# A change to a kernel

A Trainium2 kernel in Tile. Each change is traced through the code before it is run; then its result is given, and at the end why.

## The inputs

From the reference program:

~~~python
D_MODEL = 1024
BATCH = 1
SEQ = 256
DEPTH = 2
N_A_LAYERS = (DEPTH + 1) // 2
N_B_LAYERS = DEPTH - N_A_LAYERS
HEAD_DIM = 64
MEM_HEADS = 4
MEM_WIDTH = MEM_HEADS * HEAD_DIM
PRIMARY_WIDTH = D_MODEL - MEM_WIDTH
B_HEADS = PRIMARY_WIDTH // HEAD_DIM
CONV_CH = PRIMARY_WIDTH
CONV_WIDTH = 31
D_FF = 256 * ((8 * D_MODEL // 3 + 255) // 256)
MOBA_BLOCK = 256
MOBA_TOPK = 3
Q_CHUNK = 16
ROPE_THETA = 500000.0
ROPE_DIM = HEAD_DIM // 4
EPS = 1e-6
kernel_name = 'conformer_conv_moba_yoco_hybrid'
_drawn_inputs = setup_inputs
def setup_inputs(seed: int = 0) -> dict:
    key = jax.random.key(seed)
    it = iter(jax.random.split(key, 64))
    def w(shape, fan_in):
        return jax.random.normal(next(it), shape, jnp.float32) * fan_in ** -0.5
    def gain(shape):
        return 1.0 + 0.01 * jax.random.normal(next(it), shape, jnp.float32)
    def bias(shape):
        return 0.01 * jax.random.normal(next(it), shape, jnp.float32)
    x = jax.random.normal(next(it), (BATCH, SEQ, D_MODEL), jnp.float32)
    mem = jax.random.normal(next(it), (BATCH, 256, D_MODEL), jnp.float32)
    offsets = jax.random.randint(next(it), (BATCH, 1), 0, 8192, dtype=jnp.int32)
    positions = (offsets + jnp.arange(SEQ, dtype=jnp.int32)[None, :]).astype(jnp.int32)
    return {
        'x': x, 'mem': mem, 'positions': positions,
        'ffn1_norm_g': gain((DEPTH, D_MODEL)),
        'ffn1_w_gate': w((DEPTH, D_MODEL, D_FF), D_MODEL),
        'ffn1_w_up': w((DEPTH, D_MODEL, D_FF), D_MODEL),
        'ffn1_w_down': w((DEPTH, D_FF, D_MODEL), D_FF),
        'mix_norm_g': gain((DEPTH, D_MODEL)),
        'mem_norm_g': gain((DEPTH, D_MODEL)),
        'w_mem_kv': w((DEPTH, D_MODEL, 2 * MEM_WIDTH), D_MODEL),
        'mem_q_norm_g': gain((DEPTH, HEAD_DIM)),
        'mem_k_norm_g': gain((DEPTH, HEAD_DIM)),
        'w_o': w((DEPTH, PRIMARY_WIDTH + MEM_WIDTH, D_MODEL), PRIMARY_WIDTH + MEM_WIDTH),
        'ffn2_norm_g': gain((DEPTH, D_MODEL)),
        'ffn2_w_gate': w((DEPTH, D_MODEL, D_FF), D_MODEL),
        'ffn2_w_up': w((DEPTH, D_MODEL, D_FF), D_MODEL),
        'ffn2_w_down': w((DEPTH, D_FF, D_MODEL), D_FF),
        'a_w_in': w((N_A_LAYERS, D_MODEL, 2 * CONV_CH + MEM_WIDTH), D_MODEL),
        'a_dw_kernel': w((N_A_LAYERS, CONV_WIDTH, 1, CONV_CH), CONV_WIDTH),
        'a_dw_bias': bias((N_A_LAYERS, CONV_CH)),
        'a_ln_g': gain((N_A_LAYERS, CONV_CH)),
        'a_ln_b': bias((N_A_LAYERS, CONV_CH)),
        'kv_norm_g': gain((D_MODEL,)),
        'w_kv': w((D_MODEL, 2 * PRIMARY_WIDTH), D_MODEL),
        'k_norm_g': gain((HEAD_DIM,)),
        'b_w_in': w((N_B_LAYERS, D_MODEL, PRIMARY_WIDTH + MEM_WIDTH), D_MODEL),
        'b_q_norm_g': gain((N_B_LAYERS, HEAD_DIM)),
    }
def setup_inputs(seed=0):
    import zlib
    import numpy as np
    out = dict(_drawn_inputs(seed))
    spreads = {}
    factors = {'ffn1_norm_g': 8.0,
     'mix_norm_g': 8.0,
     'mem_norm_g': 8.0,
     'mem_q_norm_g': 8.0,
     'mem_k_norm_g': 8.0,
     'ffn2_norm_g': 8.0,
     'a_dw_bias': 35.936,
     'a_ln_g': 64.0,
     'a_ln_b': 64.0,
     'kv_norm_g': 34.272,
     'k_norm_g': 35.813,
     'b_q_norm_g': 38.359}
    for name, (base, spread) in spreads.items():
        noise = np.random.default_rng([zlib.crc32(name.encode()), seed]).standard_normal(out[name].shape)
        drawn = base * np.exp(spread * noise) if base else spread * noise
        out[name] = __import__('jax').numpy.asarray(drawn.astype(out[name].dtype))
    for name, factor in factors.items():
        out[name] = (out[name] * factor).astype(out[name].dtype)
    return out
~~~

## The kernel

This version passes the check below. Parts that the changes do not touch are left out, as marked.

~~~python
from contextlib import ExitStack
import numpy as np
import concourse.bass as bass
import concourse.tile as tile
from concourse import mybir
from concourse._compat import with_exitstack
F32 = mybir.dt.float32
F32R = mybir.dt.float32r
BF16 = mybir.dt.bfloat16
I32 = mybir.dt.int32
AF = mybir.ActivationFunctionType
ALU = mybir.AluOpType
AX = mybir.AxisListType
P = 128
DM = 1024
KD = DM // P
SEQ = 256
NT = SEQ // P
DFF = 2816
KF = DFF // P
HD = 64
MEM_HEADS = 4
MW = MEM_HEADS * HD
PW = DM - MW
BH = PW // HD
NPAIR = BH // 2
CC = PW // P
TAPS = 31
PAD = TAPS - 1
ROT = 16
HALF = ROT // 2
EPS = 1e-6
SCALE = HD ** -0.5
CH = 2048
HC = 1024
NB = 2 * MW
WARM = 13
MASKED = 1e30
GROUP = 512
REST = PW - GROUP
FREQS = P // 2
BLOCK = P - PAD
BLOCKS = (SEQ + BLOCK - 1) // BLOCK
WINDOWS = ((0, 0), (0, 1), (1, 1), (1, 2))
D_SPEC = 0
D_FWD = HC
D_INV = D_FWD + len(WINDOWS) * P
ND = D_INV + BLOCK
TERMS = 3 * 32
MEM_AT = 9
WIDE = HC + 64
# ... lines 52 to 71 stand in the diff
X_PIECES = [slice(0, 1), slice(1, 2), slice(2, 3), slice(3, 4), slice(4, 6), slice(6, 8)]
QUARTERS = [slice(i * CH // 4, (i + 1) * CH // 4) for i in range(4)]
HALVES = [slice(0, HC), slice(HC, CH)]
# ... lines 75 to 82 stand in the diff
    "0x1.72ba420000000p-10", "0x1.1f91f00000000p-12", "0x1.be21880000000p-15", "0x1.5a0f4e0000000p-17")]
TWO_PI = 6.283185307179586
PI_1 = 6.28125
PI_2 = 0.0019340515136718750
PI_3 = TWO_PI - PI_1 - PI_2
ROUND = 12582912.0
V_FFN1, V_MIX, V_MEM, V_FFN2, V_KV = 0, 16, 32, 48, 64
V_CB = 72
V_LG = V_CB + CC
V_LB = V_LG + CC
V_QG = V_LB + CC
NV = V_QG + 2
G_MQ, G_MK, G_K, G_Q = 0, 1, 3, 4
NG = 5
C_ID, C_MASK, C_FREQ = 0, P, 2 * P
NCONST = 2 * P + HALF
@with_exitstack
def tile_kernel(ctx: ExitStack, tc: tile.TileContext, w, xT, memT, pos, vec, hg, const, spec, out):
    nc = tc.nc
    cp = ctx.enter_context(tc.tile_pool(name="cp", bufs=1))
# ... lines 103 to 109 left out
    cst = cp.tile([P, NCONST], F32, name="cst")
# ... lines 111 to 118 left out
    ident = cst[:, C_ID:C_ID + P]
# ... lines 120 to 122 left out
    for i in range(WARM):
        nc.tensor.matmul(pw[:, :2 * P], busy, busy[:, None, :].to_broadcast([P, 2, P]), start=True, stop=True)
# ... lines 125 to 127 left out
    state = {"chunk": 0, "half": 0, "raw": None, "order": "", "last": {}, "between": None, "made": [], "opens": None}
# ... lines 129 to 171 left out
    dve, act, gps = Ordered(nc.vector, "V"), Ordered(nc.scalar, "A"), Ordered(nc.gpsimd, "G")
    def A(i):
        return in_order("A", i)
    def V(i):
        return in_order("V", i)
# ... lines 177 to 184 left out
    def mmul(*a, **k):
        return in_order("P", nc.tensor.matmul(*a, **k))
    def transp(*a, **k):
        i = in_order("P", nc.tensor.transpose(*a, **k))
# ... lines 189 to 201 left out
    def half_hi():
# ... lines 203 to 206 left out
        at = slice(TOKEN_AT.get(n, 0), TOKEN_AT.get(n, 0) + HC)
        wh = wp.tile([P, WIDE], F32R, name=f"wh{n}_{h}", tag="wh", bufs=4)[:, at]
        wl = wp.tile([P, WIDE], F32R, name=f"wl{n}_{h}", tag="wl", bufs=4)[:, at]
# ... lines 210 to 212 left out
        def hi(s):
            state["act"] = act.activation(wh[:, s], raw[:, s], AF.Copy)
            return state["act"]
        def lo(s):
# ... lines 217 to 221 left out
        return wh, wl, parts, hi, lo
    def make(n):
        for _ in range(n):
            wh, wl, parts, hi, lo = half_hi()
            for s in parts:
                hi(s)
                lo(s)
# ... lines 229 to 244 left out
    def mm3(o, wt, y, k, first, last, **kw):
        h, l = wt
        i = mmul(o, h, by_turns(y[:, k, 0]), start=first, stop=False, **kw)
        mmul(o, h, by_turns(y[:, k, 1]), start=False, stop=False, **kw)
        mmul(o, l, by_turns(y[:, k, 0]), start=False, stop=last, **kw)
        return i
    def mm2(o, wt, y, k, first, last, turn=None):
        h, l = wt
        a = mmul(o, h, y[:, k].rearrange("p a (b s) -> p a s b", b=2), start=first, stop=False)
# ... lines 254 to 257 left out
        b = mmul(o[:, :SEQ], l, by_turns(y[:, k, 0]), start=False, stop=last)
# ... lines 259 to 263 left out
    def both_halves(name, o, tag):
# ... lines 265 to 267 left out
        dve.tensor_tensor(rows2(a), spread(o[:, :SEQ]), rows2(c), op=ALU.add)
        return a
    def mm3_tok(o, wh, wl, y, t, k, c, first, last):
        s = slice(t * P, (t + 1) * P)
        mmul(o, y[:, k, 0, s], by_turns(wh[:, c]), start=first, stop=False)
        mmul(o, y[:, k, 0, s], by_turns(wl[:, c]), start=False, stop=False)
        mmul(o, y[:, k, 1, s], by_turns(wh[:, c]), start=False, stop=last)
# ... lines 275 to 287 left out
    def square_sum(name, acc, src, first, adder=gps):
        if first:
            act.activation(acc, src, AF.Square)
        else:
            sq = tp.tile([P, SEQ], F32, name=name, tag="sq")
            act.activation(sq, src, AF.Square)
            adder.tensor_tensor(acc, acc, sq, op=ALU.add)
    def mean_cols(name, acc):
        pr = psum(name + "p", "aux", 2)
        for i in range(NT):
            mmul(pr[:, i:i + 1], acc[:, i * P:(i + 1) * P], onec, start=True, stop=True)
        v = tp.tile([P, NT], F32, name=name + "v", tag="rv")
        state["stat"] = dve.tensor_scalar(v, pr[:, :NT], EPS, None, op0=ALU.add)
# ... lines 301 to 310 left out
    def bcast_rows(name, r):
        pb = psum(name + "p", "aux", 2)
        for i in range(NT):
            transp(pb[:, i * P:(i + 1) * P], r[:, i:i + 1].to_broadcast([P, P]), ident)
# ... lines 315 to 320 left out
    def ffn(name, y, acc, nexts, store=False, quick=False, hook=None, after=None, hook_down=None, r=None, plan=None,
# ... lines 322 to 328 left out
        rb = None if r is None else bcast_rows(name + "nb", r)
# ... lines 330 to 333 left out
        def rows():
            norm["rb"] = bcast_rows(name + "nb", norm["r"])
# ... lines 336 to 354 left out
        for j in range(KF):
# ... lines 356 to 359 left out
            if first and j == 0:
# ... lines 361 to 366 left out
                behind(nc.scalar.dma_start(cst, const), state["act"])
                behind(nc.scalar.dma_start(vt[:, :V_CB], vec[:, :V_CB]), state["act"])
                sq = cp.tile([P, KD, SEQ], F32, name="sq0", tag="kv")
# ... lines 370 to 374 left out
                while n > 1:
                    n //= 2
                    add = dve.tensor_tensor(acc if n == 1 else sq[:, :n].rearrange("p k s -> p (k s)"),
                                                  sq[:, :n].rearrange("p k s -> p (k s)"),
                                                  sq[:, n:2 * n].rearrange("p k s -> p (k s)"), op=ALU.add)
                    if n == KD // 2:
                        behind(add, state["dve"])
# ... lines 382 to 385 left out
            else:
                at = ("sc", 2) if first and j == 2 else ()
                pg, pu = psum(f"{name}g{j}", *at), psum(f"{name}u{j}", *at)
# ... lines 389 to 423 left out
        for m in range(KD):
# ... lines 425 to 434 left out
            if store:
                dve.tensor_tensor(rows2(x[:, m]), spread(po[:, :SEQ]), rows2(x[:, m]), op=ALU.add)
                if both_sums:
                    c = tp.tile([P, SEQ], F32, name=f"{name}d{m}c", tag="cvq")
                    act.activation(rows2(c), spread(po[:, SEQ:]), AF.Copy)
                    dve.tensor_tensor(x[:, m], x[:, m], c, op=ALU.add)
# ... lines 441 to 448 left out
            dve.tensor_tensor(x[:, m], d, x[:, m], op=ALU.add)
# ... lines 450 to 457 left out
    def heads_norm(name, t, n):
# ... lines 459 to 461 left out
        dve.tensor_reduce(ms[:, :n], sq[:, :n * HD].rearrange("p (h d) -> p h d", d=HD), axis=AX.X, op=ALU.add)
        return ms
    def rope(name, q, cos, sin, a=None, b=None, on=lambda i: i):
# ... lines 465 to 468 left out
        def heads(table):
            return table[:, :, None, :].to_broadcast([P, n, h, table.shape[2]])
# ... lines 471 to 473 left out
        on(dve.tensor_tensor(q[:, :, :, :ROT], a, b, op=ALU.add))
    def gain_b(g, n):
        return gt[:, None, g * HD:(g + 1) * HD].to_broadcast([P, n, HD])
    def to_heads_T(name, src, dst, pair0, t, tag="aux", scale=1.0):
        pp = psum(name, tag, 2)
        for i in range(2):
            transp(pp[:, i * P:(i + 1) * P], src[:, i * P:(i + 1) * P], ident)
# ... lines 481 to 495 left out
    def keys(name, r, g, dst, pair0, rot, defer=None, gq=None, tag="aux"):
# ... lines 497 to 503 left out
        def normed(t, tt):
            ms = heads_norm(f"{name}s{t}", tt, 4)
            v = tp.tile([P, 4], F32, name=f"{name}v{t}", tag="hv")
            dve.tensor_scalar(v, ms, 1.0 / HD, EPS, op0=ALU.mult, op1=ALU.add)
# ... lines 508 to 510 left out
            dve.tensor_tensor(t3, t3, rk[:, :, None].to_broadcast([P, 4, HD]), op=ALU.mult)
            gps.tensor_tensor(t3, t3, gain_b(g, 4), op=ALU.mult)
            if rot:
                rope(f"{name}o{t}", t3[:, None], cosT[:, t:t + 1], sinT[:, t:t + 1])
# ... lines 515 to 518 left out
            else:
                defer.append(turn)
        use.taken_out, use.normed = taken_out, normed
        return use
    def values(name, r, dst, col0):
        def use(t, o):
            act.activation(dst[:, t, col0:col0 + MW], o, AF.Copy, scale=r[:, t:t + 1])
        return use
    def attend_pair(name, qT, kT, v, vcol0, pair, causal, tag, done, pr, pT, o_tag=("mm", 4), pp_tag="aux"):
        hs = [slice(e * HD, (e + 1) * HD) for e in range(2)]
        S = [psum(f"{name}s{e}", tag, 2) for e in range(2)]
        spans = ((0, P), (P, 3 * P)) if causal else ((0, SEQ), (SEQ, 2 * SEQ))
        width = spans[1][1]
        opened = []
        for t, (lo, hi) in enumerate(spans):
            for e in range(2):
                i = mmul(S[e][:, lo:hi], qT[hs[e], pair, t * P:(t + 1) * P], kT[hs[e], pair, :hi - lo],
                         start=t == 0 or not causal, stop=not causal, skip_group_check=causal)
                if t:
                    behind(i, opened[e])
                opened.append(i)
        if causal:
            for e in range(2):
                mmul(S[e].rearrange("p (a b) -> p a b", b=2 * P)[:, :, :P], identb,
                     maskb[:, None, :].to_broadcast([P, 2, P]), start=False, stop=True, skip_group_check=True)
        yield
        nb = [tp.tile([P, NT], F32, name=f"{name}n{e}", tag="nb", bufs=4) for e in range(2)]
        for e in range(2):
            if causal:
                for t, (lo, hi) in enumerate(spans):
                    in_order("V", dve.tensor_reduce(nb[e][:, t:t + 1], S[e][:, lo:hi], axis=AX.X, op=ALU.min))
            else:
                in_order("V", dve.tensor_reduce(nb[e], S[e].rearrange("p (t k) -> p t k", t=NT), axis=AX.X,
                                                      op=ALU.min))
        yield
        sm = [tp.tile([P, NT], F32, name=f"{name}u{e}", tag="sm", bufs=4) for e in range(2)]
        for e in range(2):
            for t, (lo, hi) in enumerate(spans):
                state["func"] = in_order("A", act.activation(
                    pr[e][:, lo:hi], S[e][:, lo:hi], AF.Exp, bias=nb[e][:, t:t + 1], scale=-1.0,
                    accum_out=sm[e][:, t:t + 1]))
        yield
        for e in range(2):
            rs = tp.tile([P, NT], F32, name=f"{name}rs{e}", tag="rs", bufs=4)
            in_order("V", dve.reciprocal(rs, sm[e]))
            for t, (lo, hi) in enumerate(spans):
                in_order("V", dve.tensor_scalar(pr[e][:, lo:hi], pr[e][:, lo:hi], rs[:, t:t + 1], None,
# ... lines 566 to 568 left out
        if causal:
# ... lines 570 to 572 left out
        for e in range(2):
            for src, dst in blocks:
                transp(pp[e][:, dst:dst + P], pr[e][:, src:src + P], ident)
        yield
        in_order("A", act.activation(pT[0][:, :width], pp[0][:, :width], AF.Copy))
        if causal:
            in_order("A", act.activation(pT[1][:, :width], pp[1][:, :width], AF.Copy))
        else:
            in_order("V", dve.tensor_copy(pT[1][:, :width], pp[1][:, :width]))
# ... lines 582 to 584 left out
        for e in range(2):
            mmul(o[hs[e], :SEQ], v[:, 0, vc[e]], pT[e][:, :SEQ], start=True, stop=False)
        for e in range(2):
            if causal:
                mmul(o[hs[e], P:SEQ], v[:, 1, vc[e]], pT[e][:, SEQ:SEQ + P], start=False, stop=True)
            else:
                mmul(o[hs[e], :SEQ], v[:, 1, vc[e]], pT[e][:, SEQ:], start=False, stop=True)
# ... lines 592 to 595 left out
        for _ in range(n):
# ... lines 597 to 620 left out
    def out_end(m, o, ys, acc, g, name):
        dve.tensor_tensor(x[:, m], o, x[:, m], op=ALU.add)
# ... lines 623 to 626 left out
    for k in range(KD):
        h, l = scaled_split(y, x[:, k], k, None, k % 2 == 0)
        if k == 0:
            state["opens"] = l
            wh, wl, parts, hi, lo = half_hi()
            for s in W_PIECES[0][:2]:
                hi(s)
            lo(parts[0])
        elif k == 1:
            behind(h, state["act"])
            behind(l, state["dve"])
            state["lead"] = state["act"]
            hi(parts[1])
            lo(parts[1])
            state["made"].append((wh, wl))
    kv0 = []
    def prepare(j):
        if j == MEM_AT:
            my = mem_prep(0, y_tiles("my0"), range(KD))
            kv0.extend(mem_kv(0, my, rm))
        if j == 12:
            dve.tensor_copy(identb, ident)
            dve.tensor_copy(maskb, cst[:, C_MASK:C_MASK + P])
            for gn in (gt[:, G_MQ * HD:(G_MQ + 1) * HD], vt[:, V_QG:V_QG + 2]):
                dve.tensor_scalar(gn, gn, -1.0, None, op0=ALU.mult)
            for r in (0, HD):
                dve.memset(vt[r:r + ROT, V_QG + 1:V_QG + 2], -1.0)
        if j == 13:
            pm = psum("cbm", "aux", 2)
            mmul(pm[:, :CC], onem, vt[:, V_CB:V_CB + CC], start=True, stop=True)
            total = tp.tile([P, 1], F32, name="cbt", tag="cbt", bufs=1)
            dve.tensor_reduce(total, pm[:, :CC], axis=AX.X, op=ALU.add)
            dve.tensor_scalar(cb, vt[:, V_CB:V_CB + CC], total, None, op0=ALU.subtract)
            raw = dft[0][:, D_FWD:D_INV]
            act.activation(fwd[:, 0], raw, AF.Copy)
            dve.tensor_tensor(fwd[:, 1], raw, fwd[:, 0].bitcast(F32), op=ALU.subtract)
        if j == 14:
            posf = cp.tile([P, NT], F32, name="posf")
            dve.tensor_copy(posf, pt)
            ang = cp.tile([P, NT, HALF], F32, name="ang")
            for i in range(NT):
                dve.tensor_scalar(ang[:, i], cst[:, C_FREQ:C_FREQ + HALF], posf[:, i:i + 1], None, op0=ALU.mult)
            for shift, dst in ((0.25, cosT), (0.0, sinT)):
                kk = tp.tile([P, NT, HALF], F32, name="kk", tag="kk")
                dve.tensor_scalar(kk, ang, 1.0 / TWO_PI, shift, op0=ALU.mult, op1=ALU.add)
                dve.tensor_scalar(kk, kk, ROUND, ROUND, op0=ALU.add, op1=ALU.subtract)
                rr = tp.tile([P, NT, HALF], F32, name="rr", tag="rr")
                dve.scalar_tensor_tensor(rr, kk, -PI_1, ang, op0=ALU.mult, op1=ALU.add)
                dve.scalar_tensor_tensor(rr, kk, -PI_2, rr, op0=ALU.mult, op1=ALU.add)
                dve.scalar_tensor_tensor(rr, kk, -PI_3, rr, op0=ALU.mult, op1=ALU.add)
                if shift:
                    dve.tensor_scalar(rr, rr, TWO_PI / 4, None, op0=ALU.add)
# ... lines 679 to 682 left out
                else:
                    dve.tensor_scalar(dst[:, :, :HALF], dst[:, :, HALF:], -1.0, None, op0=ALU.mult)
            g = gt[:, G_Q * HD:G_Q * HD + ROT]
            dve.tensor_tensor(cosQ, cosT, g[:, None].to_broadcast([P, NT, ROT]), op=ALU.mult)
            for to, fr in ((slice(0, HALF), slice(HALF, ROT)), (slice(HALF, ROT), slice(0, HALF))):
                dve.tensor_tensor(sinQ[:, :, to], sinT[:, :, to], g[:, None, fr].to_broadcast([P, NT, HALF]),
                                        op=ALU.mult)
        if j == 5:
            nc.sync.dma_start(vt[:, V_CB:], vec[:, V_CB:])
            nc.sync.dma_start(pt, pos)
            nc.sync.dma_start(gt, hg)
            nc.sync.dma_start(mT, memT)
            dft.append(cp.tile([P, ND], F32, name="dft", tag="kv"))
            nc.sync.dma_start(dft[0], spec)
        if j != 8:
            return
        macc = tp.tile([P, SEQ], F32, name="macc", tag="macc", bufs=1)
        for k in range(KD):
            square_sum(f"mq{k}", macc, mT[:, k], k == 0)
        dve.tensor_copy(rm, rstd_cols("rm_", macc))
    identb = cp.tile([P, P], BF16, name="identb")
    maskb = cp.tile([P, P], BF16, name="maskb")
    cosT = cp.tile([P, NT, ROT], F32, name="cosT")
    sinT = cp.tile([P, NT, ROT], F32, name="sinT")
    cosQ = cp.tile([P, NT, ROT], F32, name="cosQ")
    sinQ = cp.tile([P, NT, ROT], F32, name="sinQ")
    rm = cp.tile([P, NT], F32, name="rm")
    dft = []
    cb = cp.tile([P, CC], F32, name="cb")
    fwd = cp.tile([P, 2, len(WINDOWS) * P], F32R, name="fwd")
    my1 = []
    def memory1(m):
        if not my1:
            my1.append(y_tiles("my1"))
        mem_prep(1, my1[0], (m,))
    (y,), acc = ffn("a", y, None, (V_MIX,), quick=True, hook=prepare, after=AF.Exp, hook_down=memory1,
                    plan={(3, "g", 0): "mean", (3, "u", 0): "rows"})
    hc = cp.tile([P, KF * 2 * SEQ], F32, name="hc", tag="hs")
    taken = [0]
    def place(*shape):
        n = int(np.prod(shape))
        taken[0] += n
# ... lines 725 to 753 left out
    def spectrum(wc):
        pa, pb, pc = psum("spa", "sc", 2), psum("spb", "sc", 2), psum("spc", "aux", 2)
        for i, o in enumerate((pa, pb)):
            mmul(o, wc[:TERMS, i * P:(i + 1) * P], wc[:TERMS, 2 * P:2 * P + GROUP], start=True, stop=True)
            mmul(pc[:, i * REST:(i + 1) * REST], wc[:TERMS, i * P:(i + 1) * P], wc[:TERMS, 2 * P + GROUP:], start=True,
# ... lines 759 to 776 left out
    def parts(t, hl, cols):
        hi, lo = hl
        n = cols.stop - cols.start
        s = slice(t * n, (t + 1) * n)
        act.activation(hi[:, s], tok[:, t, cols], AF.Copy)
        dve.tensor_tensor(lo[:, s], tok[:, t, cols], hi[:, s].bitcast(F32), op=ALU.subtract)
    def forward(hl, cols, outs):
        n = cols.stop - cols.start
        hi, lo = hl
        for b in range(BLOCKS):
            mine = [(i, t) for i, (t, bb) in enumerate(WINDOWS) if bb == b]
            for j, (i, t) in enumerate(mine):
                s, f = slice(t * n, (t + 1) * n), slice(i * P, (i + 1) * P)
                mmul(outs[b], fwd[:, 0, f], by_turns(hi[:, s]), start=j == 0, stop=False)
                mmul(outs[b], fwd[:, 0, f], by_turns(lo[:, s]), start=False, stop=False)
                mmul(outs[b], fwd[:, 1, f], by_turns(hi[:, s]), start=False, stop=j == len(mine) - 1)
# ... lines 793 to 801 left out
    def joined(cols, b):
        dve.scalar_tensor_tensor(prod[:, b, cols], prod[:, b, cols], 1.0, swap[:, b, cols], op0=ALU.mult, op1=ALU.add,
# ... lines 804 to 809 left out
    def center():
        dve.tensor_tensor(sums[:, 0], sums[:, 0], sums[:, 1], op=ALU.add)
        dve.tensor_scalar(sums[:, 0], sums[:, 0], -1.0 / PW, None, op0=ALU.mult)
    def centered(b):
        if b == 1:
            act.activation(prod[:, b], prod[:, b], AF.Identity, bias=sums[:, 0, b:b + 1])
        else:
            dve.tensor_scalar(prod[:, b], prod[:, b], sums[:, 0, b:b + 1], None, op0=ALU.add)
    def inverse(c, o):
        for b in range(BLOCKS):
            n = min(BLOCK, SEQ - b * BLOCK)
            mmul(o[:, b * BLOCK:b * BLOCK + n], prod[:, b, c * P:(c + 1) * P], inv[:, :n], start=True, stop=True)
        act.activation(sqs[:, c], o, AF.Square, bias=bias[c])
    def keep_cv(c, o):
        dve.tensor_scalar(cv[:, c], o, bias[c], None, op0=ALU.add)
# ... lines 825 to 842 left out
        for _ in range(n):
            next(head, None)
    def queries0(t):
        o = mq[t][:, :MW]
# ... lines 847 to 851 left out
        dve.tensor_scalar(v_, ms, rr["e"][:, t:t + 1], None, op0=ALU.add)
        c = tp.tile([P, 4], F32, name=f"mq0c{t}", tag="hr")
        gps.tensor_tensor(c, v_, mhalf[:, :4], op=ALU.pow)
        def scaled():
            dve.tensor_tensor(q3, q3, c[:, :, None].to_broadcast([P, 4, HD]), op=ALU.mult)
# ... lines 857 to 863 left out
    mq = [psum(f"mq0{t}") for t in range(NT)]
    head = columns("mq0", mq, MW)
# ... lines 866 to 876 left out
    for scaled, _ in q2:
# ... lines 878 to 882 left out
    for _, turn in q2:
# ... lines 884 to 900 left out
    for _ in range(2):
# ... lines 902 to 923 left out
    pr = [psum(f"cr{t}") for t in range(NT)]
    head = columns("cr", pr)
# ... lines 926 to 934 left out
    for t in range(NT):
        gate(t, pr[t][:, REST:], rest)
        glu(t, pr[t][:, :REST], rest)
# ... lines 938 to 955 left out
    whd, wld, whole, hi, lo = half_hi()
    hi(whole[0])
# ... lines 958 to 960 left out
    lo(whole[0])
# ... lines 962 to 965 left out
    def variance(c, first, last):
        for i in range(NT):
            mmul(pv[:, i:i + 1], sqs[:, c, i * P:(i + 1) * P], onel, start=first and i == 0, stop=last,
                 skip_group_check=True)
    for c in range(CC):
# ... lines 971 to 975 left out
        if 1 <= c < 3:
            gps.tensor_tensor(sqs[:, 0], sqs[:, 0], sqs[:, c], op=ALU.add)
    dve.tensor_tensor(sqs[:, CC - 2], sqs[:, CC - 2], sqs[:, CC - 1], op=ALU.add)
# ... lines 979 to 985 left out
    dve.tensor_scalar(vc, pv[:, :NT], EPS, None, op0=ALU.add)
# ... lines 987 to 991 left out
    for i in range(NT):
        transp(rlb[:, i * P:(i + 1) * P], rl[:, i:i + 1].to_broadcast([P, P]), ident)
# ... lines 994 to 1036 left out
    squares = cp.tile([P, KD, SEQ], F32, name="osq", tag="t8k")
    def out_y(m):
        scaled_split(ys, x[:, m], m, V_FFN2)
        act.activation(squares[:, m], x[:, m], AF.Square)
    def out_x(m, po):
        o = rows2(both_halves(f"oad{m}", po, "g")) if m < KD - 1 else spread(po[:, :SEQ])
        dve.tensor_tensor(rows2(x[:, m]), o, rows2(x[:, m]), op=ALU.add)
        if m == KD - 1:
            out_y(m - 1)
            wh, wl, (whole,), _, lo = ends[0]
            lo(whole)
# ... lines 1048 to 1072 left out
    def sum_squares():
        n = KD
        while n > 1:
            n //= 2
            dve.tensor_tensor(acc if n == 1 else squares[:, :n].rearrange("p k s -> p (k s)"),
                              squares[:, :n].rearrange("p k s -> p (k s)"),
                              squares[:, n:2 * n].rearrange("p k s -> p (k s)"), op=ALU.add)
# ... lines 1080 to 1092 left out
    (y,), acc = ffn("c", y, acc, (V_MIX + KD,), after=AF.Exp, r=rkv,
# ... lines 1094 to 1108 left out
    def step(name):
        def add(f):
            steps[name] = f
        return add
# ... lines 1113 to 1115 left out
    for i in range(20):
        @step(f"hi{i}")
        def _(i=i):
            halves[i] = half_hi()
            for s in halves[i][2]:
                j = A(halves[i][3](s))
            if i == 4:
                behind(j, state["ends"][0])
            if i >= 16:
                state["made"].append(halves[i][:2])
        @step(f"lo{i}")
        def _(i=i):
            for s in halves[i][2]:
                j = V(halves[i][4](s))
            if i == 3:
                behind(j, state["ends"][1])
    eps = place(NT)
    @step("rq")
    def _():
        steps["rq_sum"] = psum("rqp", "aux", 2)
        for t in range(NT):
            mmul(steps["rq_sum"][:, t:t + 1], acc[:, t * P:(t + 1) * P], onec, start=True, stop=True)
    @step("re")
    def _():
        V(dve.tensor_scalar(eps, steps["rq_sum"][:, :NT], EPS, HD * EPS, op0=ALU.add, op1=ALU.mult))
    def queries1(name, u, units, turned):
# ... lines 1142 to 1144 left out
        at = {}
        for j in range(4):
            for t in range(NT):
                @step(f"{name}.{j}{t}")
                def _(j=j, t=t):
                    if j == 0:
                        at[t] = psum(f"{name}J{t}")
                    wh, wl = halves[4 * u + j][:2]
                    for i in range(2):
                        k = 2 * j + i
                        mm3_tok(at[t], wh, wl, y, t, k, slice(i * 2 * MW, (i + 1) * 2 * MW), k == 0, k == KD - 1)
        for t in range(NT):
            def o3(t):
                return at[t].rearrange("p (h d) -> p h d", d=HD)
            @step(f"{name}.sq{t}")
            def _(t=t):
                A(act.activation(sq[:, t], o3(t), AF.Square))
            @step(f"{name}.rd{t}")
            def _(t=t):
                V(dve.tensor_reduce(ms[:, t], sq[:, t], axis=AX.X, op=ALU.add))
                V(dve.tensor_scalar(ms[:, t], ms[:, t], eps[:, t:t + 1], None, op0=ALU.add))
            @step(f"{name}.pw{t}")
            def _(t=t):
                G(gps.tensor_tensor(c[:, t], ms[:, t], mhalf[:, :n], op=ALU.pow))
            @step(f"{name}.sc{t}")
            def _(t=t):
                V(dve.tensor_tensor(q[:, t], o3(t), c[:, t, :, None].to_broadcast([P, n, HD]), op=ALU.mult))
        own = q[:, :, turned]
        ra, rb_ = (place(NT, own.shape[2], ROT) for _ in range(2))
        @step(f"{name}.rope")
        def _():
            rope(name, own, cosQ, sinQ, ra, rb_, V)
        for h0, (unit, pair0) in zip((0, 4), units):
            @step(f"{unit}.T")
            def _(unit=unit, h0=h0):
                at[unit] = psum(f"{unit}T", "aux", 2)
                for i in range(2):
                    for t in range(NT):
                        transp(at[unit][:, (i * NT + t) * P:(i * NT + t + 1) * P],
                               q[:, t, h0 + 2 * i:h0 + 2 * i + 2].rearrange("p h d -> p (h d)"), ident)
            @step(f"{unit}.ev")
            def _(unit=unit, pair0=pair0):
                A(act.activation(qT[:, pair0:pair0 + 2].rearrange("p a s -> p (a s)"), at[unit], AF.Copy))
    prs = [[place(2 * SEQ) for _ in range(2)] for _ in range(2)]
    pTs2 = [[place(2 * SEQ) for _ in range(2)] for _ in range(2)]
    def heads_pair(name, p, qT, kT, v, pair, causal, kc):
        pTs = pTs2[p % 2]
        hs = [slice(e * HD, (e + 1) * HD) for e in range(2)]
        vc = [slice(pair * P + e * HD, pair * P + (e + 1) * HD) for e in range(2)]
        spans = ((0, P), (P, 3 * P)) if causal else ((0, SEQ), (SEQ, 2 * SEQ))
        width = spans[1][1]
        nb, sm, rs = ([place(NT) for _ in range(2)] for _ in range(3))
        pr = prs[p % 2]
        at = {}
        @step(f"{name}.S")
        def _():
            S = at["S"] = [psum(f"{name}s{e}", *(("mm", 4) if p % 2 else ("sc", 2))) for e in range(2)]
            opened = []
            for t, (lo, hi) in enumerate(spans):
                for e in range(2):
                    i = mmul(S[e][:, lo:hi], qT[hs[e], pair, t * P:(t + 1) * P], kT[hs[e], pair, :hi - lo],
                             start=t == 0 or not causal, stop=not causal, skip_group_check=causal)
                    if t:
                        behind(i, opened[e])
                    opened.append(i)
        if causal:
            @step(f"{name}.K")
            def _():
                S = at["S"]
                for e in range(2):
                    mmul(S[e].rearrange("p (a b) -> p a b", b=2 * P)[:, :, :P], identb,
                         maskb[:, None, :].to_broadcast([P, 2, P]), start=False, stop=True, skip_group_check=True)
        for e in range(2):
            @step(f"{name}.mn{e}")
            def _(e=e):
                S = at["S"][e]
                if causal:
                    for t, (lo, hi) in enumerate(spans):
                        V(dve.tensor_reduce(nb[e][:, t:t + 1], S[:, lo:hi], axis=AX.X, op=ALU.min))
                else:
                    V(dve.tensor_reduce(nb[e], S.rearrange("p (t k) -> p t k", t=NT), axis=AX.X, op=ALU.min))
            @step(f"{name}.ex{e}")
            def _(e=e):
                for t, (lo, hi) in enumerate(spans):
                    state["func"] = A(act.activation(pr[e][:, lo:hi], at["S"][e][:, lo:hi], AF.Exp,
                                                           bias=nb[e][:, t:t + 1], scale=-1.0,
                                                           accum_out=sm[e][:, t:t + 1]))
            def divide(e, on, keep):
                for t, (lo, hi) in enumerate(spans):
                    keep(on.tensor_scalar(pr[e][:, lo:hi], pr[e][:, lo:hi], rs[e][:, t:t + 1], None, op0=ALU.mult))
            @step(f"{name}.rc{e}")
            def _(e=e):
                V(dve.reciprocal(rs[e], sm[e]))
            @step(f"{name}.nm{e}")
            def _(e=e):
                if (name, e) in ON_POOL:
                    divide(e, gps, lambda i: i)
                else:
                    divide(e, dve, lambda i: i)
            @step(f"{name}.tr{e}")
            def _(e=e):
                at[e] = psum(f"{name}pp{e}", "aux", 2)
                if causal:
                    blocks = ((0, 0), (P, P), (2 * P, 2 * P))
                else:
                    blocks = ((0, 0), (P, 2 * P), (2 * P, P), (3 * P, 3 * P))
                for a, b in blocks:
                    transp(at[e][:, b:b + P], pr[e][:, a:a + P], ident)
            @step(f"{name}.ev{e}")
            def _(e=e):
                if (name, e) not in ON_VECTOR:
                    A(act.activation(pTs[e][:, :width], at[e][:, :width], AF.Copy))
                else:
                    V(dve.tensor_copy(pTs[e][:, :width], at[e][:, :width]))
        @step(f"{name}.o")
        def _():
            o = at["o"] = psum(f"{name}o", *(("aux", 2) if kc in (CC - 2, CC - 1) else ()))
            for e in range(2):
                mmul(o[hs[e], :SEQ], v[:, 0, vc[e]], pTs[e][:, :SEQ], start=True, stop=False)
            for e in range(2):
                if causal:
                    mmul(o[hs[e], P:SEQ], v[:, 1, vc[e]], pTs[e][:, SEQ:SEQ + P], start=False, stop=True)
                else:
                    mmul(o[hs[e], :SEQ], v[:, 1, vc[e]], pTs[e][:, SEQ:], start=False, stop=True)
        @step(f"{name}.hi")
        def _():
            A(act.activation(cat[:, kc, 0], at["o"][:, :SEQ], AF.Copy))
        @step(f"{name}.lo")
        def _():
            V(dve.tensor_tensor(cat[:, kc, 1], at["o"][:, :SEQ], cat[:, kc, 0].bitcast(F32), op=ALU.subtract))
    @step("tab")
    def _():
        A(act.activation(warm, onec, AF.Silu))
    sums = new_acc("obacc")
    squares = place(KD, SEQ)
    seen = []
    def output(mp):
        at = {}
        def product(h, i):
            wh, wl = halves[8 + 4 * h + mp][:2]
            for j, k in enumerate(OUT_KS[4 * h:4 * h + 4]):
                s = slice((i * 4 + j) * P, (i * 4 + j + 1) * P)
                opens = h == 0 and j == 0
                first = mm3(at["o"][:, i * SEQ:(i + 1) * SEQ], (wh[:, s], wl[:, s]), cat, k, opens and i == 0,
                            h == 1 and j == 3, skip_group_check=True)
                if opens and i == 0:
                    at["first"] = first
                elif opens:
                    behind(first, at["first"])
        @step(f"x{mp}.0")
        def _():
            at["o"] = psum(f"obo{mp}")
            for i in range(2):
                product(0, i)
        for i in range(2):
            m = 2 * mp + i
            @step(f"x{mp}.1{i}")
            def _(i=i):
                product(1, i)
            @step(f"e{m}.x")
            def _(m=m, i=i):
                V(dve.tensor_tensor(rows2(x[:, m]), spread(at["o"][:, i * SEQ:(i + 1) * SEQ]), rows2(x[:, m]), op=ALU.add))
            gm = vt[:, V_FFN2 + KD + m:V_FFN2 + KD + m + 1]
            @step(f"e{m}.h")
            def _(m=m, gm=gm):
                A(act.activation(ys[:, m, 0], x[:, m], AF.Copy, scale=gm))
            @step(f"e{m}.l")
            def _(m=m, gm=gm):
                V(dve.scalar_tensor_tensor(ys[:, m, 1], x[:, m], gm, ys[:, m, 0].bitcast(F32), op0=ALU.mult,
                                                 op1=ALU.subtract))
            @step(f"e{m}.q")
            def _(m=m):
                A(act.activation(squares[:, m], x[:, m], AF.Square))
            @step(f"e{m}.a")
            def _(m=m):
                seen.append(m)
                if len(seen) > 1:
                    G(gps.tensor_tensor(sums, squares[:, seen[0]] if len(seen) == 2 else sums, squares[:, m],
                                              op=ALU.add))
    kT, v = kv1
    queries1("p", 0, (("mq", NPAIR), ("b0", 0)), slice(4, 8))
    queries1("r", 1, (("b1", 2), ("b2", 4)), slice(0, 8))
# ... lines 1327 to 1339 left out
def _pack_weights(np_, d):
# ... lines 1341 to 1346 left out
    def pair(m0, m1, n):
        a, b = a_tiles(m0, KD, n), a_tiles(m1, KD, n)
        chunks(np_.stack([a, b], axis=2))
# ... lines 1350 to 1358 left out
    def ffn_kv(which, layer, memory):
        pair(d[f"{which}_w_gate"][layer], d[f"{which}_w_up"][layer], KF)
        if memory:
# ... lines 1362 to 1364 left out
            parts.append(np_.concatenate([up[:MEM_AT], kv, up[MEM_AT:]], axis=0))
# ... lines 1366 to 1368 left out
    parts[0] = np_.concatenate([head.transpose(1, 0, 2), parts[0][2:]], axis=0)
# ... lines 1370 to 1373 left out
    cols(np_.concatenate([w_in[:, GROUP:PW], w_in[:, PW + GROUP:2 * PW]], axis=1))
# ... lines 1375 to 1380 left out
    cols(np_.concatenate([b_in[:, PW:], b_in[:, :PW]], axis=1))
    out_pairs(d["w_o"][1])
    ffn_kv("ffn2", 1, False)
    packed = np_.ascontiguousarray(np_.concatenate(parts, axis=0))
# ... lines 1385 to 1389 left out
def _pack_vectors(np_, d):
    def c(v):
        return v.reshape(-1, P).T
# ... lines 1393 to 1397 left out
    parts.append(np_.tile(np_.stack([d["mem_q_norm_g"][1], d["b_q_norm_g"][0]], axis=1), (2, 1)))
    return np_.ascontiguousarray(np_.concatenate(parts, axis=1))
def _spectral(np_, d):
    f = np_.arange(FREQS)
    def rows(n):
        a = 2 * np_.pi / P * f[:, None] * n[None, :]
        t = np_.concatenate([np_.cos(a), -np_.sin(a)], axis=0)
# ... lines 1405 to 1408 left out
    real = np_.concatenate([c[:FREQS], c[FREQS:FREQS + 1], c[1:FREQS]], axis=0)
    imag = np_.concatenate([-c[FREQS:], c[FREQS:]], axis=0)
    imag[0] = imag[FREQS] = 0.0
    for i in range(3):
        r = slice(32 * i, 32 * i + TAPS)
        out[r, :P], out[r, P:2 * P] = real.T, imag.T
        out[r, 2 * P:HC] = d["a_dw_kernel"][0, :, 0, :]
    whole = rows(np_.arange(P))
    for i, (t, b) in enumerate(WINDOWS):
        n = t * P + np_.arange(P) - (b * BLOCK - PAD)
        inside = (n >= 0) & (n < P)
        out[inside, D_FWD + i * P:D_FWD + (i + 1) * P] = whole[:, n[inside]].T
# ... lines 1421 to 1424 left out
def _constants(np_):
# ... lines 1426 to 1428 left out
    c[:, C_MASK:C_MASK + P] = np_.where(k <= q, 0.0, MASKED)
    c[:, C_FREQ:] = np_.asarray(INV_FREQ, np_.float32)[None, :]
    return c
def kernel(**inputs):
# ... lines 1433 to 1435 left out
    def tr(a):
        return np.ascontiguousarray(a[0].T.reshape(KD, P, SEQ).transpose(1, 0, 2))
    hg = np.concatenate([d["mem_q_norm_g"][0], d["mem_k_norm_g"][0], d["mem_k_norm_g"][1],
                         d["k_norm_g"], d["b_q_norm_g"][0]])
    arrays = {
        "w": _pack_weights(np, d),
        "xT": _in_pieces(np, np.concatenate([d["ffn1_norm_g"][0].reshape(KD, P).T, tr(d["x"]).reshape(P, KD * SEQ)],
                                            axis=1), [x_columns(s) for s in X_PIECES]),
        "memT": tr(d["mem"]),
        "pos": np.ascontiguousarray(d["positions"].reshape(NT, P).T),
# ... lines 1446 to 1458 left out
    return np.ascontiguousarray(got.reshape(DM, SEQ).T)[None]
~~~

## The check

Each version is built for the chip and then run in the instruction-level simulator with its race detector on. The run must end, and the outputs must be finite and agree with the reference within bounds. A version can fail by a data race, a semaphore race, a deadlock, NaN or inf, wrong values, a read of memory that it has not written, or a refusal by the build. The simulator fills memory that was never written with NaN and refuses most reads of bytes that still belong to an earlier tile. Tile gives a tile its slot at its first write; tiles of one tag take their slots in the order in which the code first writes them, while other ready work may be reordered; a deadlock over slots is found when the kernel is built. The race detector takes semaphore waits and drains, with what follows from them, as order. Queue order serves between TensorE's matmuls and transposes, except in the row-tile case below; on another engine it does not order a compute instruction's write after an earlier compute instruction's read, whatever the distance. It also counts as data races, when nothing orders them, two engines on one PSUM bank and 32-partition quadrant, reads included; two matmuls from different row tiles of one tiling mode into one bank and quadrant; and two Pool instructions in which different Q7 cores both read or both write the same 16 partitions, the cores being counted from each operand's start partition. A wait on an engine's compute instruction covers its earlier compute instructions. Most reads of SBUF or PSUM bytes last written under another tensor's name are refused, padding included.

## Change 1, to the kernel above

~~~diff
--- before.py
+++ after.py
@@ -52,20 +52,20 @@
 TOKEN_AT = {**dict.fromkeys((*range(9, 11), *range(36, 44), *range(81, 87), *range(120, 124)), 40),
             35: 16}
 MIX1 = """
-hi0 lo0 p.00 hi1 lo1 hi2 hi3 p.01 lo2 lo3 p.11 p.21 p.31 rq re hi4 p.10 p.20 p.sq1 p.rd1 p.pw1 hi5 lo4 lo5 p.sc1 p.30
-p.sq0 p.rd0 hi6 lo6 hi7 r.00 r.01 r.11 p.pw0 hi8 r.21 lo7 p.sc0 mq.T r.31 p.rope b0.T lo8 mq.ev m0.S r.sq1 r.rd1
-m0.mn0 m1.S m1.mn0 m0.mn1 b0.ev m1.mn1 m0.ex0 m1.ex0 m0.rc0 r.10 m1.rc0 m1.nm0 r.20 r.30 m1.ex1 r.pw1 m0.nm0 r.sc1
-m1.tr0 m1.rc1 m1.nm1 m1.tr1 m0.ex1 r.sq0 a1.S m0.rc1 a1.K m0.nm1 m1.ev0 r.rd0 m1.ev1 a1.mn0 hi9 hi10 a1.mn1 r.pw0
-m0.tr0 m0.ev0 m0.tr1 m0.ev1 r.sc0 r.rope a1.ex0 a1.rc0 a1.nm0 a0.S a1.ex1 a1.rc1 m1.o m1.hi m0.o m0.hi a0.K b1.T
-a0.mn1 b2.T a0.mn0 m1.lo b1.ev a0.ex1 a1.tr0 a0.ex0 b2.ev a1.ev0 a0.rc1 a1.nm1 a3.S a3.K a1.tr1 a1.ev1 a0.nm1 a3.mn0
-a0.rc0 a0.nm0 a3.ex0 a2.S a0.tr1 a0.ev1 a3.mn1 m0.lo a3.ex1 a3.rc0 a3.nm0 a2.K a0.tr0 a2.mn1 a2.ex1 a0.ev0 a5.S a1.o
-a1.hi a0.o a5.K a2.mn0 a2.ex0 a3.rc1 a3.tr0 a3.ev0 a2.rc1 a2.nm1 a2.tr1 a2.ev1 a5.mn0 a2.rc0 a2.nm0 a0.hi a4.S a4.K
-a1.lo a0.lo a5.ex0 a3.nm1 a4.mn1 a5.mn1 hi11 a2.tr0 a2.ev0 a3.tr1 a5.rc0 a3.ev1 x0.0 a3.o a5.ex1 a5.nm0 a4.ex1 lo9
-a2.o a5.rc1 hi12 a5.nm1 a5.tr0 a2.hi a4.rc1 a4.mn0 a4.ex0 lo10 a3.hi a5.tr1 a4.rc0 a5.ev1 a2.lo x1.0 a5.ev0 hi13 lo13
-a4.nm1 a4.tr1 a4.nm0 a4.tr0 a4.ev0 a4.ev1 x2.0 hi14 lo11 a3.lo lo12 tab a5.o a5.hi lo14 a4.o a4.hi a4.lo x3.0 hi15
-a5.lo x0.10 x1.10 e0.x e0.h e0.l e0.q x0.11 e2.x e2.q x1.11 lo15 e1.x e0.a hi16 lo16 x2.10 hi17 e3.x x3.11 lo17 e4.x
-e2.a e1.h e1.l e3.q e3.a e3.h e3.l e2.h e1.q e1.a e2.l e4.q e4.h e4.a x3.10 e7.x e7.q e7.a e4.l e6.x e6.q e6.h x2.11
-e5.x e5.h e5.q e6.l e6.a e5.a e5.l e7.h e7.l hi18 hi19 lo18 lo19
+hi0 lo0 hi1 lo1 hi2 hi3 lo2 lo3 p.00 p.01 rq hi4 p.11 re p.21 p.31 p.10 p.sq1 p.20 lo4 p.30 hi5 r.00 p.rd1 hi6 p.sq0
+lo5 p.pw1 p.sc1 r.01 r.11 hi7 p.rd0 lo6 p.pw0 lo7 p.sc0 hi8 r.21 mq.T r.31 mq.ev m0.S m1.S lo8 r.sq1 p.rope b0.T
+m0.mn0 m0.mn1 m0.ex0 b0.ev m1.mn0 m1.mn1 r.10 m0.rc0 m1.ex0 r.rd1 m1.rc0 r.20 m1.nm0 m1.ex1 m0.ex1 m1.rc1 r.30 r.sq0
+m1.nm1 m1.tr0 m0.rc1 m0.nm0 r.pw1 m1.tr1 a1.S m0.nm1 r.rd0 m1.ev0 r.sc1 m1.ev1 a1.K m0.tr0 a1.mn0 a1.mn1 m0.tr1 r.pw0
+a0.S hi9 m0.ev0 m1.o r.sc0 a1.ex0 m0.ev1 a1.ex1 m0.o a1.rc0 a0.K r.rope a1.nm0 b1.T a1.rc1 a1.tr0 a1.nm1 hi10 a0.mn0
+a0.mn1 a1.ev0 m1.hi b1.ev m0.hi a0.ex0 a3.S m0.lo a0.ex1 m1.lo a3.K a0.rc0 a3.mn0 b2.T a0.rc1 a1.tr1 b2.ev a3.ex0 a2.S
+a5.S a3.mn1 a2.K a0.nm0 a1.ev1 a0.nm1 a3.rc0 a3.ex1 a3.nm0 a0.tr0 a2.mn1 a0.tr1 a1.o a0.ev1 a0.ev0 a2.mn0 a0.o a5.K
+a2.ex1 a2.rc1 a3.tr0 a2.nm1 a3.rc1 a2.ex0 a1.hi a2.rc0 a2.tr1 a0.hi a2.nm0 a0.lo a3.nm1 a3.ev0 a4.S a4.K a2.tr0 a1.lo
+a5.mn0 a5.mn1 a2.ev1 a3.tr1 a4.mn0 x0.0 a3.ev1 a2.ev0 a5.ex1 a4.ex0 a2.o a4.mn1 a5.ex0 a5.rc1 a5.nm1 lo9 a4.ex1 a5.rc0
+a5.nm0 hi11 a3.o a3.hi hi12 a4.rc1 a2.hi a4.rc0 a5.tr1 a4.nm1 a5.tr0 a5.ev0 x1.0 lo10 a4.nm0 tab a5.ev1 a4.tr1 a3.lo
+a4.tr0 lo11 x2.0 a4.ev1 hi13 lo12 a4.ev0 lo13 hi14 a2.lo a4.o a5.o x3.0 a5.hi a4.hi hi15 a5.lo a4.lo x0.11 x1.10 lo14
+e1.x x0.10 e2.x e1.h e2.h hi16 e1.q e1.l lo15 x1.11 x3.10 e0.x x2.10 e0.q e1.a e0.h lo16 hi17 e0.l e3.x e3.q x2.11
+e6.x lo17 e4.x e2.l e6.q e5.x e2.q e6.h e3.h e6.l e4.h e4.l e4.q e3.l x3.11 e7.x e4.a e5.h hi18 e5.q e7.q e2.a e7.h
+e5.l lo18 e3.a e6.a e7.a hi19 e5.a e7.l e0.a lo19
 """.split()
 AHEAD = 3
 EARLY = 3
@@ -75,8 +75,8 @@
 W_PIECES = [[slice(0, CH // 8), slice(CH // 8, CH // 4), *QUARTERS[1:]], HALVES, HALVES]
 def x_columns(tiles):
     return slice(KD + tiles.start * SEQ if tiles.start else 0, KD + tiles.stop * SEQ)
-ON_POOL = (("a1", 1), ("a3", 0), ("a3", 1), ("a4", 0), ("a4", 1), ("m0", 0))
-ON_VECTOR = (("a0", 0), ("a1", 0), ("a3", 1), ("a4", 0), ("a5", 1), ("m0", 1))
+ON_POOL = (("a0", 0), ("a1", 0), ("a1", 1), ("a3", 0), ("a3", 1), ("a4", 0), ("a5", 1), ("m0", 0))
+ON_VECTOR = (("a0", 1), ("a1", 0), ("a1", 1), ("a3", 1), ("a4", 0), ("a4", 1), ("a5", 1))
 OUT_KS = (6, 7, 0, 1, 2, 3, 4, 5)
 INV_FREQ = [float.fromhex(h) for h in (
     "0x1.0000000000000p+0", "0x1.8d27600000000p-3", "0x1.3411900000000p-5", "0x1.ddee9e0000000p-8",
~~~

### Trace

1. The diff in order.
   - Hunk 1 rewrites the text of `MIX1`. It alters the order in which the steps of layer 1's mixer are emitted: the weight halves (`wh`/`wl`, 4 slots each), the PSUM tags `aux` (2), `sc` (2) and the default tag, and the shared buffers `prs`, `pTs2`, `cat`, `squares` and `sums`.
   - Hunk 2 alters `ON_POOL`: a0 e0 and a5 e1 are new, so their `.nm` multiply moves to GpSimd. `ON_VECTOR` gains (a0,1), (a1,1), (a4,1), (a5,0) and loses (a0,0) and (m0,1), which changes the engine of the `.ev` copy out of `aux`.

   Lines 1327 to 1339, which walk the list and call `heads_pair`, are left out, so the `p` and `kc` of each unit are not printed.

2. Is any step dropped, so that a buffer is never written? Counted per unit: p and r each have eight products, two each of sq, rd, pw and sc, and one rope. mq, b0, b1 and b2 have T and ev. Each m pair has S, two each of mn, ex, rc, nm, tr and ev, then o, hi, lo; each a pair has the same plus K. x0 to x3 have .0, .10, .11; e0 to e7 have x, h, l, q, a; hi and lo run 0 to 19; rq, re and tab appear. None is missing. hi0..hi19 are ascending, as `half_hi()` needs, and lo0..lo19 are ascending too (the old list had lo13 before lo11).

3. Weight slots: does `hi(i)` wait for a reader that is emitted later? `halves[4*u+j]` gives p halves 0-3 and r halves 4-7; `halves[8 + 4 * h + mp]` gives x.0 halves 8-11 and x.1 halves 12-15.
   - First trips: hi4 needs p.00 and p.01, both just before it. hi5 needs p.11 and p.10; hi6 needs p.21 and p.20; hi7 needs p.31 and p.30. All are earlier.
   - Middle: hi8 follows r.00 and r.01; hi9 follows r.11 and r.10; hi10 follows r.21 and r.20; hi11 follows r.31 and r.30. hi12 follows x0.0, hi13 follows x1.0, hi14 follows x2.0, hi15 follows x3.0.
   - Last: hi16 follows x0.11 and x0.10; hi17 follows x1.10 and x1.11; hi18 follows x2.10 and x2.11; hi19 follows x3.10 and x3.11.

   Each lo precedes its first product: lo4 before r.00, lo5 before r.11, lo8 before x0.0, lo12 before x0.11, lo15 before x3.10. The raw tile's slots are in left-out lines. The furthest that hi runs ahead of an outstanding lo is hi12 over lo10, against hi14 over lo11 in the old list, so the demand for raw does not grow.

4. Accumulation in the query products. `k == 0` starts and `k == KD - 1` stops, so for each t j 0 must come first and j 3 last. Two t use two PSUM tiles, so neither start clears the other's bits. re precedes p.rd1; each pw follows its rd, and each sc its pw. mq.T follows both p.sc; b0.T follows p.rope; b1.T and b2.T follow r.rope, itself after r.sc1 and r.sc0.

5. Query availability. mq.ev precedes m0.S and b0.ev precedes a1.S. b1 fills pairs 2 and 3, and b1.ev precedes a3.S and a2.S. b2.ev precedes a3.ex0, a2.S and then a5.S, so even the earlier a5.S reads written `qT`.

6. Tag `aux`, 2 banks, counting live tiles. rq is freed at re. mq.T is freed at mq.ev, b0.T at b0.ev. m1.tr0 and m1.tr1 make 2, and both ev come before m0.tr0. m0.tr0 and m0.tr1 make 2; m0.ev0 and m0.ev1 free both before b1.T. b1.T and a1.tr0 make 2, freed by a1.ev0 and b1.ev. b2.T and a1.tr1 make 2, freed by b2.ev and a1.ev1. a0.tr0 and a0.tr1 make 2, both freed. a3.tr0 and a2.tr1 make 2; a3.ev0 frees one for a2.tr0, a2.ev1 one for a3.tr1. a5.tr1 and a5.tr0 make 2; a5.ev0 and a5.ev1 both precede a4.tr1. a4's two are freed before a4.o and a5.o, the `aux` outputs if kc is 4 and 5. The count never reaches 3.

7. Score tiles: `("mm", 4) if p % 2 else ("sc", 2)`. The new a5.S comes before a3.ex1. Does it find two slots? The p values are unseen, so the old list has to bound them. It has a1.tr0 after a0.ex1, a3.ex0 before a0.tr0, a2.ex1 before a3.tr1, a5.ex0 before a2.tr0 and a4.ex1 before a5.tr1, so a1, a3, a5 share one parity and a0, a2, a4 the other. If a-odd is the odd parity, a5 draws from `mm`: a3's S[1] is live plus two, making 3. If a-odd were even, `sc` would hold a3's S[1] when a5 asks for two, and a cycle would result. The names a0..a5 with kc and pair 0..5 point to odd p for a5; the deciding call is left out.

8. Tag `mm` on that reading, taking the default tag as `mm`, 4 banks.
   - pJ0, pJ1 and rJ0 make 3. p.sc1 frees one before r.01; p.sc0 leaves the two r tiles. m1.S makes 4.
   - m1's are freed by its ex steps; a1.S again makes 4. r.sc1 frees one, m1.o makes 4, r.sc0 makes 3. a1.ex0 and a1.ex1 leave 1, m0.o makes 2, and a3.S makes 4 before m0.lo and m1.lo.
   - a3.S[1] and a5's two make 3; a3.ex1 leaves 2; a1.o and a0.o make 4. a0.lo and a1.lo leave 2, x0.0 makes 3.
   - a5.ex1, a2.o, a5.ex0 and a3.o leave x0, a2.o and a3.o: 3. x1.0 makes 4. a3.lo frees one before x2.0, and a2.lo one before x3.0. The count never passes 4.

   `sc` goes m0, a0, a2, a4, each after the earlier pair's two ex steps.

9. Could shared `prs` or `pTs2` be overwritten early, giving finite wrong values? Even: m0.tr0/1 precede a0.ex0; a0.tr0/1 precede a2.ex1; a2.tr1/0 precede a4.ex0. Odd: m1.tr precede a1.ex0; a1.tr1 precedes a3.ex0; a3.tr1 precedes a5.ex1. For pT: m1.o precedes a1.ev0, m0.o a0.ev1, a1.o a3.ev0, a0.o a2.ev1, a3.o a5.ev0, a2.o a4.ev1. No overwrite.

10. Engine moves. `on.tensor_scalar(pr[e]...)` on GpSimd touches `pr` and `rs`, both from `place`, carved from SBUF tile `hc`; GpSimd cannot touch PSUM, as the Trainium skill states, and no operand here is in PSUM. All operands span the same partitions, so each Q7 core meets its own 16. The moved `.ev` copies read PSUM with VectorE or ScalarE, both allowed by the skill. Within each chain rc, nm, tr, ev and o keep their order, a0.nm0 and a5.nm1 included; Tile's semaphores cover the crossings.

11. Output. x.0 reads `cat` 6, 7, 0, 1, so m0, m1, a0, a1 must be finished: a1.lo is the last and precedes x0.0. a2.lo to a5.lo precede x0.11. x0.11 now runs before x0.10; the start belongs to x0.0 alone and columns are disjoint, so either order sums right. e1.x reads a bank that x0.10 writes next; Tile serializes that pair, with e1.x first, and e1.x needs only earlier steps. Every e.x follows its x step, h precedes l, and q precedes a. The first `.a` is e1, so e4.a adds squares[1] and squares[4], both written.

12. Weighing: no printed dependency points backwards, no tag overflows on the natural parity, and no shared buffer is reused early. The riskiest new access is a5.S before a3.ex1, closed by `("mm", 4) if p % 2` if a5 has odd p. The residual risk is a slot deadlock there or something in left-out lines. The forecast is a pass.

Verdict before the run: it passes the check (chance of passing: 88 in 100).

### Result

The version passed the check. It also gave the right result on a Trainium2 chip.

## Why change 1 passed

A near version produced NaN or inf:

~~~text
NonfiniteError: dt.float32@room_7302_set+4610:[[11264, 128], [1, 128]]_acted has 331 nonfinite elements, 2.020263671875%
~~~

From that version to this one (the hunks that bear on the fault; 5 others are left out):

~~~diff
--- before.py
+++ after.py
@@ -54,18 +53,18 @@
             35: 16}
 MIX1 = """
-hi0 lo0 p.00 hi1 lo1 hi2 hi3 p.01 lo2 lo3 p.11 p.21 p.31 rq re hi4 p.10 p.20 p.sq1 p.rd1 p.pw1 hi5 lo4 lo5 p.sc1 p.30
-p.sq0 p.rd0 hi6 lo6 hi7 r.00 r.01 r.11 p.pw0 hi8 r.21 lo7 p.sc0 mq.T r.31 p.rope b0.T lo8 mq.ev m0.S r.sq1 r.rd1
-m0.mn0 m1.S m1.mn0 m0.mn1 b0.ev m1.mn1 m0.ex0 m1.ex0 m0.rc0 r.10 m1.rc0 m1.nm0 r.20 r.30 m1.ex1 r.pw1 m0.nm0 r.sc1
-m1.tr0 m1.rc1 m1.nm1 m1.tr1 m0.ex1 r.sq0 a1.S m0.rc1 m0.nm1 m1.ev0 r.rd0 m1.ev1 a1.mn0 hi9 hi10 a1.mn1 r.pw0
-m0.tr0 m0.ev0 m0.tr1 m0.ev1 r.sc0 r.rope a1.ex0 a1.rc0 a1.nm0 a0.S a1.ex1 a1.rc1 m1.o m1.hi m0.o m0.hi b1.T
-a0.mn1 b2.T a0.mn0 m1.lo b1.ev a0.ex1 a1.tr0 a0.ex0 b2.ev a1.ev0 a0.rc1 a1.nm1 a3.S a1.tr1 a1.ev1 a0.nm1 a3.mn0
-a0.rc0 a0.nm0 a3.ex0 a2.S a0.tr1 a0.ev1 a3.mn1 m0.lo a3.ex1 a3.rc0 a3.nm0 a0.tr0 a2.mn1 a2.ex1 a0.ev0 a5.S a1.o
-a1.hi a0.o a2.mn0 a2.ex0 a3.rc1 a3.tr0 a3.ev0 a2.rc1 a2.nm1 a2.tr1 a2.ev1 a5.mn0 a2.rc0 a2.nm0 a0.hi a4.S
-a1.lo a0.lo a5.ex0 a3.nm1 a4.mn1 a5.mn1 hi11 a2.tr0 a2.ev0 a3.tr1 a5.rc0 a3.ev1 x0.0 a3.o a5.ex1 a5.nm0 a4.ex1 lo9
-a2.o a5.rc1 hi12 a5.nm1 a5.tr0 a2.hi a4.rc1 a4.mn0 a4.ex0 lo10 a3.hi a5.tr1 a4.rc0 a5.ev1 a2.lo x1.0 a5.ev0 hi13 lo13
-a4.nm1 a4.tr1 a4.nm0 a4.tr0 a4.ev0 a4.ev1 x2.0 hi14 lo11 a3.lo lo12 tab a5.o a5.hi lo14 a4.o a4.hi a4.lo x3.0 hi15
-a5.lo x0.10 x1.10 e0.x e0.h e0.l e0.q x0.11 e2.x e2.q x1.11 lo15 e1.x e0.a hi16 lo16 x2.10 hi17 e3.x x3.11 lo17 e4.x
-e2.a e1.h e1.l e3.q e3.a e3.h e3.l e2.h e1.q e1.a e2.l e4.q e4.h e4.a x3.10 e7.x e7.q e7.a e4.l e6.x e6.q e6.h x2.11
-e5.x e5.h e5.q e6.l e6.a e5.a e5.l e7.h e7.l hi18 hi19 lo18 lo19
+hi0 lo0 hi1 lo1 hi2 hi3 lo2 lo3 p.00 p.01 rq hi4 p.11 re p.21 p.31 p.10 p.sq1 p.20 lo4 p.30 hi5 r.00 p.rd1 hi6 p.sq0
+lo5 p.pw1 p.sc1 r.01 r.11 hi7 p.rd0 lo6 p.pw0 lo7 p.sc0 hi8 r.21 mq.T r.31 mq.ev m0.S m1.S lo8 r.sq1 p.rope b0.T
+m0.mn0 m0.mn1 m0.ex0 b0.ev m1.mn0 m1.mn1 r.10 m0.rc0 m1.ex0 r.rd1 m1.rc0 r.20 m1.nm0 m1.ex1 m0.ex1 m1.rc1 r.30 r.sq0
+m1.nm1 m1.tr0 m0.rc1 m0.nm0 r.pw1 m1.tr1 a1.S m0.nm1 r.rd0 m1.ev0 r.sc1 m1.ev1 a1.K m0.tr0 a1.mn0 a1.mn1 m0.tr1 r.pw0
+a0.S hi9 m0.ev0 m1.o r.sc0 a1.ex0 m0.ev1 a1.ex1 m0.o a1.rc0 a0.K r.rope a1.nm0 b1.T a1.rc1 a1.tr0 a1.nm1 hi10 a0.mn0
+a0.mn1 a1.ev0 m1.hi b1.ev m0.hi a0.ex0 a3.S m0.lo a0.ex1 m1.lo a3.K a0.rc0 a3.mn0 b2.T a0.rc1 a1.tr1 b2.ev a3.ex0 a2.S
+a5.S a3.mn1 a2.K a0.nm0 a1.ev1 a0.nm1 a3.rc0 a3.ex1 a3.nm0 a0.tr0 a2.mn1 a0.tr1 a1.o a0.ev1 a0.ev0 a2.mn0 a0.o a5.K
+a2.ex1 a2.rc1 a3.tr0 a2.nm1 a3.rc1 a2.ex0 a1.hi a2.rc0 a2.tr1 a0.hi a2.nm0 a0.lo a3.nm1 a3.ev0 a4.S a4.K a2.tr0 a1.lo
+a5.mn0 a5.mn1 a2.ev1 a3.tr1 a4.mn0 x0.0 a3.ev1 a2.ev0 a5.ex1 a4.ex0 a2.o a4.mn1 a5.ex0 a5.rc1 a5.nm1 lo9 a4.ex1 a5.rc0
+a5.nm0 hi11 a3.o a3.hi hi12 a4.rc1 a2.hi a4.rc0 a5.tr1 a4.nm1 a5.tr0 a5.ev0 x1.0 lo10 a4.nm0 tab a5.ev1 a4.tr1 a3.lo
+a4.tr0 lo11 x2.0 a4.ev1 hi13 lo12 a4.ev0 lo13 hi14 a2.lo a4.o a5.o x3.0 a5.hi a4.hi hi15 a5.lo a4.lo x0.11 x1.10 lo14
+e1.x x0.10 e2.x e1.h e2.h hi16 e1.q e1.l lo15 x1.11 x3.10 e0.x x2.10 e0.q e1.a e0.h lo16 hi17 e0.l e3.x e3.q x2.11
+e6.x lo17 e4.x e2.l e6.q e5.x e2.q e6.h e3.h e6.l e4.h e4.l e4.q e3.l x3.11 e7.x e4.a e5.h hi18 e5.q e7.q e2.a e7.h
+e5.l lo18 e3.a e6.a e7.a hi19 e5.a e7.l e0.a lo19
 """.split()
 AHEAD = 3
@@ -1185,6 +1188,4 @@
     prs = [[place(2 * SEQ) for _ in range(2)] for _ in range(2)]
     pTs2 = [[place(2 * SEQ) for _ in range(2)] for _ in range(2)]
-    def masked(e):
-        return squares[:, 2 * e:2 * e + 2].rearrange("p k s -> p (k s)")
     def heads_pair(name, p, qT, kT, v, pair, causal, kc):
         pTs = pTs2[p % 2]
@@ -1203,8 +1204,15 @@
                 for e in range(2):
                     i = mmul(S[e][:, lo:hi], qT[hs[e], pair, t * P:(t + 1) * P], kT[hs[e], pair, :hi - lo],
-                             start=True, stop=True)
+                             start=t == 0 or not causal, stop=not causal, skip_group_check=causal)
                     if t:
                         behind(i, opened[e])
                     opened.append(i)
+        if causal:
+            @step(f"{name}.K")
+            def _():
+                S = at["S"]
+                for e in range(2):
+                    mmul(S[e].rearrange("p (a b) -> p a b", b=2 * P)[:, :, :P], identb,
+                         maskb[:, None, :].to_broadcast([P, 2, P]), start=False, stop=True, skip_group_check=True)
         for e in range(2):
             @step(f"{name}.mn{e}")
@@ -1213,6 +1221,5 @@
                 if causal:
                     for t, (lo, hi) in enumerate(spans):
-                        V(dve.tensor_tensor_reduce(masked(e)[:, lo:hi], S[:, lo:hi], masks[:, lo:hi], 1.0, FAR,
-                                                   ALU.add, ALU.min, nb[e][:, t:t + 1]))
+                        V(dve.tensor_reduce(nb[e][:, t:t + 1], S[:, lo:hi], axis=AX.X, op=ALU.min))
                 else:
                     V(dve.tensor_reduce(nb[e], S.rearrange("p (t k) -> p t k", t=NT), axis=AX.X, op=ALU.min))
@@ -1220,5 +1227,5 @@
             def _(e=e):
                 for t, (lo, hi) in enumerate(spans):
-                    state["func"] = A(act.activation(pr[e][:, lo:hi], (masked(e) if causal else at["S"][e])[:, lo:hi], AF.Exp,
+                    state["func"] = A(act.activation(pr[e][:, lo:hi], at["S"][e][:, lo:hi], AF.Exp,
                                                            bias=nb[e][:, t:t + 1], scale=-1.0,
                                                            accum_out=sm[e][:, t:t + 1]))
~~~

The risky place is the interleaving of two pairs' minimum and exponent steps. The new `MIX1` has `a5.mn0 a5.mn1`, then `a4.mn0`, then `a5.ex1 a4.ex0`, then `a5.ex0`. It holds because both steps read the pair's own score tile: the mask is added in PSUM by the `.K` matmuls, which stand between `.S` and the first `.mn` for all six a pairs, and the exponent reads `at["S"][e][:, lo:hi]`.

The near version put the masked scores in `masked(e)`, a slice of `squares` that depends on `e` alone. Its list runs `a4.mn1 a5.mn1`, then `a5.ex1`, then `a4.ex1`. So a5 overwrites `masked(1)`, and a4's Exp takes a5's scores with a4's own `nb` as bias. That bias no longer bounds the exponent, so Exp overflows. Tile orders the accesses as written, so no race appears.

The message fits: row length 11264 is `KF * 2 * SEQ`, the size of `hc`, though the tile it names, `room`, is not in the printed lines; the 128 columns fit the first causal span; `_acted` fits the activation; 331 of 16384 is 2.02%. It does not name the pair, so a4 with `e` 1 is likely; it is the only pair in that list with such an overwrite. The rule, one scratch per pair in flight, comes from the code. The new order with the shared scratch was not run.

The trace in hindsight. Steps 7 to 9 decided it: score tiles, PSUM counts and the reuse of `prs` and `pTs2`, whose recounts stand. False is step 1: "`ON_VECTOR` gains (a0,1), (a1,1), (a4,1), (a5,0)"; the list gains three, and (a5,0) is in neither list. Its `ON_POOL` line also leaves out the gain of (a1,0) and the loss of (a4,1). No step tested `.K` or `.mn` against `.ex` for each pair; those orders hold. Step 7's parity of a5 rested on the left-out call, and the pass does not settle it. Its claim that with a5 in `sc` "a cycle would result" is not borne out by the printed steps: a5.S would wait for a3.ex1, which needs a3.mn1 and steps before a5.S, but nothing that TensorE runs after a5.S. Its order "a1.tr0 after a0.ex1" also compares different buffers, `pr[0]` and `pr[1]`; a1.tr1 after a0.ex1 is the order that separates a1 from a0. Step 10's tile `hc` was a guess too, since the near version's message names `room`. Step 8's reading of the default tag and step 6's `kc` values for a4 and a5 were also guesses; the pass fits them without proving them. Raw slots were left out too.

To carry over. When a step list is reordered, check for each scratch that its index separates every pair in flight: between a pair's write and its last read, no other pair may write the same slice.
